# A change to a kernel

A Trainium2 kernel in Tile. Each change is traced through the code before it is run; then its result is given, and at the end why.

## The inputs

From the reference program:

~~~python
D_MODEL = 1024
BATCH = 1
SEQ = 1024
DEPTH = 1
N_META = 16
D_MIX = D_MODEL
EPS = 1e-6
DIFF_HEADS = 4
DIFF_QK_DIM = 64
DIFF_V_DIM = 2 * DIFF_QK_DIM
DIFF_WIDTH = DIFF_HEADS * DIFF_V_DIM
ATTN_BLOCK = 128
REL_BUCKETS = 32
REL_MAX_DIST = 128
HGRN_HEADS = 4
HGRN_EXPAND = 128
HGRN_WIDTH = D_MIX - DIFF_WIDTH
HGRN_HEAD_V = HGRN_WIDTH // HGRN_HEADS
HGRN_KDIM = HGRN_HEADS * HGRN_EXPAND
HGRN_CHUNK = 16
COL_SIZES = [DIFF_HEADS * 2 * DIFF_QK_DIM,
             DIFF_HEADS * 2 * DIFF_QK_DIM,
             DIFF_WIDTH,
             HGRN_KDIM,
             HGRN_KDIM,
             HGRN_WIDTH,
             HGRN_WIDTH]
IN_COLS = sum(COL_SIZES)
SPLITS = [int(s) for s in np.cumsum(COL_SIZES)[:-1]]
D_FF = 2816
CONV_WIDTH = 3
kernel_name = "hymba_diffattn_hgrn2_convffn_layer"
_drawn_inputs = setup_inputs
def setup_inputs(seed: int = 0) -> dict:
    key = jax.random.key(seed)
    ks = jax.random.split(key, 17)
    f32 = jnp.float32
    def nrm(k, shape, s):
        return jax.random.normal(k, shape, f32) * s
    def gain(k, shape):
        return 1.0 + 0.02 * jax.random.normal(k, shape, f32)
    return {
        "x": nrm(ks[0], (BATCH, SEQ, D_MODEL), 1.0),
        "meta_tokens": nrm(ks[1], (N_META, D_MODEL), 1.0),
        "rel_bias_table": nrm(ks[2], (REL_BUCKETS, DIFF_HEADS), 0.5),
        "hgrn_lb_logits": nrm(ks[3], (DEPTH + 1, HGRN_KDIM), 0.1),
        "ln_mix_pre": gain(ks[4], (DEPTH, D_MODEL)),
        "ln_mix_post": gain(ks[5], (DEPTH, D_MODEL)),
        "w_in": nrm(ks[6], (DEPTH, D_MODEL, IN_COLS), D_MODEL ** -0.5),
        "diff_lambda": nrm(ks[7], (DEPTH, 4, DIFF_QK_DIM), 0.1),
        "diff_subln": gain(ks[8], (DEPTH, DIFF_V_DIM)),
        "hgrn_gnorm": gain(ks[9], (DEPTH, HGRN_HEAD_V)),
        "w_out": nrm(ks[10], (DEPTH, D_MIX, D_MODEL), D_MIX ** -0.5),
        "ln_ffn_pre": gain(ks[11], (DEPTH, D_MODEL)),
        "ln_ffn_post": gain(ks[12], (DEPTH, D_MODEL)),
        "w_ffn_up": nrm(ks[13], (DEPTH, D_MODEL, 2 * D_FF), D_MODEL ** -0.5),
        "ffn_conv_w": nrm(ks[14], (DEPTH, CONV_WIDTH, 2 * D_FF), CONV_WIDTH ** -0.5),
        "ffn_conv_b": nrm(ks[15], (DEPTH, 2 * D_FF), 0.01),
        "w_ffn_down": nrm(ks[16], (DEPTH, D_FF, D_MODEL), D_FF ** -0.5),
    }
def setup_inputs(seed=0):
    import zlib
    import numpy as np
    out = dict(_drawn_inputs(seed))
    spreads = {}
    factors = {'ln_mix_post': 3.299,
     'diff_subln': 4.154,
     'hgrn_gnorm': 5.17,
     'ln_ffn_pre': 3.39,
     'ln_ffn_post': 4.999,
     'ffn_conv_b': 6.939}
    for name, (base, spread) in spreads.items():
        noise = np.random.default_rng([zlib.crc32(name.encode()), seed]).standard_normal(out[name].shape)
        drawn = base * np.exp(spread * noise) if base else spread * noise
        out[name] = __import__('jax').numpy.asarray(drawn.astype(out[name].dtype))
    for name, factor in factors.items():
        out[name] = (out[name] * factor).astype(out[name].dtype)
    return out
~~~

## The kernel

This version passes the check below. Parts that the changes do not touch are left out, as marked.

~~~python
import math
from contextlib import ExitStack, nullcontext
import concourse.bass as bass
import concourse.tile as tile
from concourse import mybir
from concourse._compat import with_exitstack
from concourse.masks import make_identity
F32 = mybir.dt.float32
F32R = mybir.dt.float32r
U8 = mybir.dt.uint8
AF = mybir.ActivationFunctionType
ALU = mybir.AluOpType
AX = mybir.AxisListType
PSUM = bass.MemoryType.PSUM
P = 128
META = 16
SEQ = 1024
L = META + SEQ
D = 1024
KD = D // P
DFF = 2816
NF = DFF // P
HEADS = 4
NBLK = 9
EPS = 1e-6
BIG = 9.0e18
NEG = -3.0e38
GROUPS = [(0, 3), (3, 6), (6, 9)]
WN = [258, 256]
C0 = [0, 514]
FA, FH, FO = 840, 800, 740
WR = 4
def start(i):
    return 0 if i == 0 else META + P * (i - 1)
def rows(i):
    return META if i == 0 else P
def place(t):
    return t + (0 if t < start(3) else 16)
class Ordered:
    def __init__(self, tc, engine, state):
        self.tc, self.engine, self.state = tc, engine, state
    def __getattr__(self, name):
        call = getattr(self.engine, name)
        def issue(*args, **kw):
            ins = call(*args, **kw)
            return self.tc.keep_in_program_order(ins) if self.state["ordered"] else ins
        return issue
def interleave(dense, sides, fill, lead=0):
    sides = list(sides)
    live = True
    def feed(budget):
        nonlocal live
        while live and budget > 0:
            c = next(dense, False)
            if c is False:
                live = False
            elif c is None:
                return
            else:
                budget -= c
    feed(lead)
    while sides:
        for s in list(sides):
            c = next(s, False)
            if c is False:
                sides.remove(s)
                continue
            feed(fill * (c or 1))
    feed(1e12)
@with_exitstack
def layer_kernel(ctx: ExitStack, tc: tile.TileContext, x, meta, xt, table, lbl, gpre, gpost, win,
# ... lines 72 to 74 left out
    V, A = Ordered(tc, nc.vector, state), Ordered(tc, nc.scalar, state)
    G = Ordered(tc, nc.gpsimd, state)
    T, SY = nc.tensor, nc.sync
    def pool(name, bufs, side="left", space=None):
        kw = {"side": side} if space is None else {"space": space}
        cm = tc.tile_pool(name=name, bufs=bufs, reuse_waits="tile", **kw)
        return cm, cm.__enter__()
    def close(*cms):
        for cm in cms:
            cm.__exit__(None, None, None)
# ... lines 85 to 91 left out
    def const(shape, name, dt=F32):
        return cp.tile(shape, dt, tag=name, name=name)
    ident = const([P, P], "ident")
# ... lines 95 to 110 left out
    hsc = dp.tile([SEQ, D], F32, tag="hsc", name="hsc")
    gsc = dp.tile([DFF, SEQ], F32, tag="gsc", name="gsc")
    tsc = dp.tile([4, DFF // 2, 512], F32, tag="tsc", name="tsc")
    msc = dp.tile([NBLK, P, 2, KD * P], F32, tag="msc", name="msc")
    rsc = dp.tile([HEADS, P * 384], F32, tag="rsc", name="rsc")
    def ps_in(name):
        return pp.tile([P, 512], F32, tag="ip", name=name, bufs=deep["ip"])
    def ps_m(name):
        return pp.tile([P, 512], F32, tag="m", name=name, bufs=deep["m"])
    def ps_s(name):
        return pp.tile([P, 2, 512], F32, tag="S", name=name)
    def split(hi, lo, raw, eng=None, after=None):
        A.copy(hi, raw)
        with nullcontext() if after is None else tc.issue_after(after.ins):
            low = (eng or G).tensor_tensor(lo, raw, hi.bitcast(F32), op=ALU.subtract)
        if eng in (None, G):
            lows.append(low)
        return low
    def load_split(src, name, where=None, bufs=4):
        raw = wp.tile([P, 512], F32, tag="wr", name=f"wr_{name}", bufs=WR)
        hi = (where or wp).tile([P, 512], F32R, tag="wh", name=f"wh_{name}", bufs=bufs)
        lo = (where or wp).tile([P, 512], F32R, tag="wl", name=f"wl_{name}", bufs=bufs)
        last_load.append(SY.dma_start(raw, src))
        split(hi, lo, raw)
        return hi, lo
    def rstd_of(dst, ss, n):
        A.activation(dst, ss, AF.Ln, bias=eps[: dst.shape[0]], scale=1.0 / n)
        return A.activation(dst, dst, AF.Exp, scale=-0.5)
    mx_cm, mxp = pool("mix", 1)
    MIX = {"X0": 2064, "X1": 2176, "X2": 2080}
    def mix_tile(tag, dt, name):
        return mxp.tile([P, MIX[tag]], dt, tag=tag, name=name)
    def gap(where, name, n):
        where.tile([P, n // 4], F32, tag=name, name=name, bufs=1)
    def long_tile(name):
        return mix_tile("X0", F32, name)
    def parts_tile(name):
        return mxp.tile([P, 2, 384], F32R, tag="ms", name=f"ms{name}", bufs=2)
    def parts_store(k, b0, b1, m, off):
        n = b1 - b0
        for l in range(2):
            SY.dma_start(msc[b0:b1, :, l, P * k:P * k + P].rearrange("b p c -> p b c"),
                         m[:, l, off:off + P * n].bitcast(F32).rearrange("p (b c) -> p b c", c=P))
    at_cm, atp = pool("at", 1)
    gap(atp, "edge", 64)
    ahi, alo = (atp.tile([P, KD, P * NBLK], F32R, tag=t, name=t) for t in ("ahi", "alo"))
    last_load, lows = [], []
    def down_sums():
        def quarter_of(k, r, c):
            kk = k + NF // 2 * r
            return wdown[P * kk: P * (kk + 1), 512 * c: 512 * (c + 1)]
        def add(j, k, src):
            with tc.issue_after(lows[-1].ins):
                G.dma_start(tsc[j][P * k: P * (k + 1)], src, accum_op=ALU.add, max_dma_last_dim=512)
        def copies(k):
            for j, r, c in ((0, 0, 1), (2, 1, 1), (1, 1, 1), (3, 1, 0)):
                with tc.issue_after(last_load[-1].ins):
                    SY.dma_start(tsc[j][P * k: P * (k + 1)], quarter_of(k, r, c))
        def firsts(k):
            add(0, k, quarter_of(k, 0, 0))
            add(2, k, quarter_of(k, 0, 1))
# ... lines 172 to 181 left out
    z_cm, zp = pool("pre", 2, "right")
    def load_m(m, name, where=None, bufs=4):
        return [load_split(win[m][:, 512 * c: 512 * (c + 1)], f"{name}_{c}", where, bufs) for c in range(2)]
    def proj_group(g, parts, name, evac):
        b0, b1 = GROUPS[g]
        t0, t1 = start(b0), start(b1 - 1) + P
        n = t1 - t0
        pt = ps_in(f"pi_{name}_{g}")
        for k in range(KD):
            yield from proj_step(pt[:, :n], parts, k, t0, t1, lambda: evac(g, b0, b1, t0, t1, pt[:, :n]))
    def proj_step(pt, parts, k, t0, t1, evac):
        cost = max(115.0, 0.42 * (t1 - t0))
        hi, lo = parts[k // 4]
# ... lines 195 to 204 left out
    gcol = zp.tile([P, KD], F32, tag="gcol", name="gcol", bufs=1)
    ones = zp.tile([P, P], F32, tag="ones", name="ones", bufs=1)
    G.memset(ones, 1.0)
    xr = []
    def open_xt(g):
        b0, b1 = GROUPS[g]
        w = KD * (start(b1 - 1) + P - start(b0))
        raw = mix_tile("X1", F32, "xr0") if g == 0 else zp.tile([P, w], F32, tag=f"xr{g}", name=f"xr{g}", bufs=1)
        xr.append(raw[:, :w].rearrange("p (k t) -> p k t", k=KD))
    def span(g):
        b0, b1 = GROUPS[g]
        return start(b0), start(b1 - 1) + P
    def load_xt(g, k0, k1):
        t0, t1 = span(g)
        SY.dma_start(xr[g][:, k0:k1], xt[:, KD * t0 + (t1 - t0) * k0:KD * t0 + (t1 - t0) * k1].rearrange("p (k t) -> p k t", k=k1 - k0))
    def cols(g):
        t0, t1 = span(g)
        return slice(place(t0), place(t0) + t1 - t0)
    def load_x(i):
        SY.dma_start(x_rows[i][: rows(i)], meta if i == 0 else x[P * (i - 1): P * i, :])
    def x_stat(i):
        r = rows(i)
        ss = zp.tile([P, 1], F32, tag="ss", name=f"ss{i}", bufs=3)
        A.activation(x_rows[i][:r], x_rows[i][:r], AF.Square, accum_out=ss[:r])
        rstd_of(ss[:r], ss[:r], D)
        dg = zp.tile([P, P], F32, tag="dg", name=f"dg{i}", bufs=3)
        A.mul(dg[:r, :r], ident[:r, :r], ss[:r])
        return dg
    def x_spread(g, stats):
        pt = ps_m(f"prs{g}")
        o = 0
        for i in range(*GROUPS[g]):
            r = rows(i)
            T.matmul(pt[:, o:o + r], ones[:r], stats[i][:r, :r], start=True, stop=True)
            o += r
        return pt[:, :o]
    def x_norm(g, k, pt):
        V.scalar_tensor_tensor(xr[g][:, k], xr[g][:, k], gcol[:, k:k + 1], pt, ALU.mult, ALU.mult)
    def x_hi(g, k):
        A.copy(ahi[:, k, cols(g)], xr[g][:, k])
    def x_lo(g, k, eng):
        return eng.tensor_tensor(alo[:, k, cols(g)], xr[g][:, k], ahi[:, k, cols(g)].bitcast(F32), op=ALU.subtract)
    def smalls():
        lg = zp.tile([P, 2, HEADS], F32, tag="lg", name="lg", bufs=1)
        SY.dma_start(lg, lbl)
        SY.dma_start(sub8, subln)
        V.tensor_scalar(sub8, sub8, 0.8, None, ALU.mult)
        SY.dma_start(gn, gnorm)
        SY.dma_start(cwt, cw)
        SY.dma_start(cbt, cb)
        lmx = zp.tile([P, HEADS], F32, tag="lmx", name="lmx", bufs=1)
        V.tensor_tensor(lmx, lg[:, 0], lg[:, 1], op=ALU.max)
        for l in range(2):
            V.tensor_tensor(lg[:, l], lg[:, l], lmx, op=ALU.subtract)
        A.activation(lg, lg, AF.Exp)
        V.tensor_tensor(lmx, lg[:, 0], lg[:, 1], op=ALU.add)
        V.reciprocal(lmx, lmx)
        V.tensor_tensor(lb, lg[:, 0], lmx, op=ALU.mult)
        V.tensor_scalar(omlb, lb, -1.0, 1.0, ALU.mult, ALU.add)
        V.tensor_scalar(nomlb, lb, -1.0, None, ALU.add)
    def lam_terms():
        lv = zp.tile([P, 4, 64], F32, tag="lv", name="lv", bufs=1)
        SY.dma_start(lv, lamv.to_broadcast([P, 256]))
        le = zp.tile([P, 2], F32, tag="le", name="le", bufs=1)
        for l in range(2):
            V.tensor_tensor(lv[:, 2 * l], lv[:, 2 * l], lv[:, 2 * l + 1], op=ALU.mult)
            V.reduce_sum(le[:, l:l + 1], lv[:, 2 * l], axis=AX.X)
        A.activation(le, le, AF.Exp)
        V.tensor_tensor(nlam, le[:, 1:2], le[:, 0:1], op=ALU.subtract)
        V.tensor_scalar(nlam, nlam, -(0.8 - 0.6 * math.exp(0.0)), None, ALU.add)
    def bias_tables():
        oh = zp.tile([64, 384], F32R, tag="oh", name="oh", bufs=1)
        raw = zp.tile([P, 384], F32, tag="rb", name="ohr", bufs=1)[:64]
        tb = zp.tile([64, HEADS], F32, tag="tb", name="tb", bufs=1)
        for l in range(2):
            SY.dma_start(raw[32 * l:32 * l + 32], onehot)
            SY.dma_start(tb[32 * l:32 * l + 32], table)
        tbb = zp.tile([64, HEADS, P], F32R, tag="tbb", name="tbb", bufs=1)
        A.copy(oh, raw)
        tbr = tb.rearrange("b (h o) -> b h o", o=1)
        V.tensor_copy(tbb, tbr.to_broadcast([64, HEADS, P]))
        V.tensor_tensor(tbb[32:], tbr[32:].to_broadcast([32, HEADS, P]), tbb[32:].bitcast(F32), op=ALU.subtract)
        for h in range(HEADS):
            pt = ps_m(f"pb{h}")
            T.matmul(pt[:, :384], tbb[:, h], oh, start=True, stop=True)
            rb = zp.tile([P, 384], F32, tag="rb", name=f"rb{h}", bufs=1)
            V.tensor_copy(rb, pt[:, :384])
            V.tensor_scalar(rb[:, :256], rb[:, :256], rb[:, 0:1], None, ALU.subtract)
            G.memset(rb[:, 256:], NEG)
            SY.dma_start(rsc[h].rearrange("(p c) -> p c", p=P), rb)
            yield
    def to_nat(dst, srcT, b0, b1, name):
        pt = ps_m(f"pn_{name}")
        j0 = max(b0, 1)
        off = start(j0) - start(b0)
        n = b1 - j0
        if b0 == 0:
            T.transpose(pt[:, 256:384], srcT[:, :P], ident)
        for j in range(n):
            T.transpose(pt[:, P * j: P * (j + 1)], srcT[:, off + P * j: off + P * (j + 1)], ident)
        if b0 == 0:
            A.copy(dst[:META, 0], pt[:META, 256:384])
        A.copy(dst[:, j0:b1], pt[:, : P * n].rearrange("p (j c) -> p j c", c=P))
    def sigmoid(dst, e, src):
        A.activation(e, src, AF.Exp, scale=-1.0)
        V.tensor_scalar(e, e, BIG, None, ALU.min)
        A.activation(e, e, AF.Ln, bias=one)
        A.activation(dst, e, AF.Exp, scale=-1.0)
# ... lines 313 to 316 left out
    def carried():
        tails = list(carry)
        carry.clear()
        return tails
    def hgrn_in(h):
        t = {
            "f": hp.tile([P, L], F32, tag="f", name=f"f{h}"),
            "kr": hp.tile([P, L], F32, tag="kr", name=f"kr{h}"),
            "vn": hp.tile([P, NBLK, P], F32, tag="vn", name=f"vn{h}"),
# ... lines 326 to 329 left out
        def ev_f(g, b0, b1, t0, t1, pt):
            fs = t["f"][:, t0:t1]
            sigmoid(fs, t["kr"][:, t0:t1], pt)
            A.activation(t["kr"][:, t0:t1], fs, AF.Identity, bias=omlb[:, h:h + 1], scale=nomlb[:, h:h + 1])
            A.activation(fs, fs, AF.Identity, bias=lb[:, h:h + 1], scale=omlb[:, h:h + 1])
        def ev_q(g, b0, b1, t0, t1, pt):
            A.mul(t["q"][:, t0:t1], pt, 128 ** -0.5)
        def ev_i(g, b0, b1, t0, t1, pt):
            ht = hp.tile([P, 384], F32, tag="ht", name=f"ht{h}_{g}", bufs=3)
            A.copy(ht[:, : t1 - t0], pt)
            late.append((t["vn"], ht, b0, b1, f"vh{h}_{g}"))
        def ev_g(g, b0, b1, t0, t1, pt):
            if g == 0:
                t["gate"] = hp.tile([P, L], F32, tag="gate", name=f"gate{h}")
            s = hp.tile([P, 384], F32, tag="sg", name=f"sg{h}_{g}")[:, : t1 - t0]
            sigmoid(s, s, pt)
            V.tensor_tensor(t["gate"][:, t0:t1], pt, s, op=ALU.mult)
        return t, [(16 + h, f"hf{h}", ev_f), (12 + h, f"hq{h}", ev_q), (20 + h, f"hi{h}", ev_i), (24 + h, f"hg{h}", ev_g)]
    def flush():
        while late:
            to_nat(*late.pop(0))
    def hgrn_head(t, done=None):
        h, f, kr, vn = t["h"], t["f"], t["kr"], t["vn"]
        big = range(1, NBLK)
        t1 = hp.tile([P, L // 2], F32, tag="tt", name=f"tt{h}")
        t2 = hp.tile([P, 384], F32, tag="ht", name=f"t2{h}", bufs=3)[:, : L // 4]
        tree = [f, t1, t2]
        a32 = hp.tile([P, 384], F32, tag="sg", name=f"a32{h}")[:, :256].rearrange("p (n c) -> p n c", n=8)
        def q(t0, t1_):
            return t["q"][:, t0:t1_]
        def halve(src, dst):
            pr = src.rearrange("p (b two) -> p b two", two=2)
            halved[0] = G.tensor_tensor(dst, pr[:, :, 0], pr[:, :, 1], op=ALU.mult)
        halve(f, t1)
        halve(t1, t2)
        def diag():
            pt = ps_m(f"pd{h}")
            for b in big:
                for g in range(4):
                    r0 = start(b) + 32 * g
                    T.matmul(pt[32 * g:32 * g + 32, 32 * (b - 1):32 * b], kr[:, r0:r0 + 32], q(r0, r0 + 32), start=True, stop=True)
            T.matmul(pt[:META, 256:272], kr[:, :META], q(0, META), start=True, stop=True)
            V.tensor_tensor(q(0, L), q(0, L), f, op=ALU.mult)
            V.tensor_tensor(a32, pt[:, :256].rearrange("p (n c) -> p n c", n=8),
                            ident32.rearrange("p (o c) -> p o c", o=1).to_broadcast([P, 8, 32]), op=ALU.mult)
            V.tensor_tensor(am[:META, 8, :META], pt[:META, 256:272], ident32[:META, :META], op=ALU.mult)
# ... lines 376 to 433 left out
        def chain(g):
# ... lines 435 to 437 left out
            kn = hp.tile([P, 3, P], F32, tag="ht", name=f"kn{nm}", bufs=3)
# ... lines 439 to 447 left out
            for c in range(nn):
                b = b0 + c
                ns = hp.tile([P, P], F32, tag="st", name=f"st{nm}_{c}", bufs=5)
# ... lines 451 to 484 left out
    def norm_tiles(nm):
        return (hp.tile([P, 3, P], F32, tag="on", name=f"on{nm}", bufs=2),
                hp.tile([P, 8], F32, tag="nss", name=f"nss{nm}", bufs=2))
    def normed(k, b0, src, on, ss, C, n, gain, nm, raw=None, gate=None):
# ... lines 489 to 496 left out
        pt = ps_m(f"ss{nm}")
        W = start(b0 + n - 1) + rows(b0 + n - 1) - start(b0)
# ... lines 499 to 504 left out
        else:
            V.scalar_tensor_tensor(raw, pt[:, :W], gain, gate, ALU.mult, ALU.mult)
        def halves(hi, lo, cols):
            A.copy(hi, raw[:, cols])
            V.tensor_tensor(lo, raw[:, cols], hi.bitcast(F32), op=ALU.subtract)
# ... lines 510 to 519 left out
    kl = [ap_.tile([P, L], F32R, tag=f"kl{m}", name=f"kl{m}") for m in range(2)]
    for m in range(2):
        G.memset(kl[m][64 * (1 - m): 64 * (2 - m)].bitcast(F32), 0.0)
    az = [ap_.tile([P, P], F32, tag=f"az{m}", name=f"az{m}") for m in range(2)]
    def attn_in(h):
        qs = [ap_.tile([P, L], F32R, tag=f"q{m}", name=f"q{m}_{h}") for m in range(2)]
        ks = [ap_.tile([P, L], F32R, tag=f"k{m}", name=f"k{m}_{h}") for m in range(2)]
        vn = ap_.tile([P, NBLK, P], F32, tag="avn", name=f"avn{h}")
        G.memset(vn[:, 0], 0.0)
        rr = ap_.tile([P, 256], F32, tag="rr", name=f"rr{h}")
        own = [slice(0, 64), slice(64, 128)]
        oth = [slice(64, 128), slice(0, 64)]
        def ev_q(g, b0, b1, t0, t1, pt):
            for m in range(2):
                A.mul(qs[m][own[m], t0:t1], pt[own[m]], 0.125)
            for m in range(2):
                V.scalar_tensor_tensor(qs[m][oth[m], t0:t1], pt[own[m]], 0.125, qs[m][own[m], t0:t1].bitcast(F32), ALU.mult, ALU.subtract)
        def ev_k(g, b0, b1, t0, t1, pt):
            for m in range(2):
                A.copy(ks[m][own[m], t0:t1], pt[own[m]])
            for m in range(2):
                V.tensor_tensor(kl[m][own[m], t0:t1], pt[own[m]], ks[m][own[m], t0:t1].bitcast(F32), op=ALU.subtract)
            for m in range(2):
                A.copy(ks[m][oth[m], t0:t1], ks[m][own[m], t0:t1].bitcast(F32))
        def ev_v(g, b0, b1, t0, t1, pt):
            vt = ap_.tile([P, 384], F32, tag="vt", name=f"vt{h}_{g}", bufs=1)
            A.copy(vt[:, : t1 - t0], pt)
            late.append((vn, vt, b0, b1, f"va{h}_{g}"))
        return (qs, ks, vn, rr), [(h, f"dq{h}", ev_q), (4 + h, f"dk{h}", ev_k), (8 + h, f"dv{h}", ev_v)]
    def attn(h, tens):
# ... lines 550 to 552 left out
        def scores(i):
            r = rows(i)
            q0 = start(i)
            W = q0 + r
            nm = f"{h}_{i}"
            pb = ap_.tile([P, 2, L], F32, tag="pb", name=f"pb{nm}", bufs=2)
            st = ap_.tile([P, 12], F32, tag="st", name=f"ast{nm}", bufs=3)
# ... lines 560 to 562 left out
            def qk_mm(dst, m, c0, n):
                T.matmul(dst, qs[m][:, q0:q0 + P], ks[m][:, c0:c0 + n], start=True, stop=False)
                T.matmul(dst, qs[m][:, q0:q0 + P], kl[m][:, c0:c0 + n], start=False, stop=True)
            nmx, sm, rc = st[:r, 0:2], st[:r, 2:4], st[:r, 4:5]
            if W <= 512:
                S = ps_s(f"S{nm}")
# ... lines 569 to 575 left out
            else:
                for m in range(2):
                    S = ps_s(f"S{nm}_{m}")
# ... lines 579 to 587 left out
                    else:
                        E = ps_s(f"E{nm}_{m}")[:, 0]
# ... lines 590 to 605 left out
        def values(i):
            r = rows(i)
            q0 = start(i)
            W = q0 + r
# ... lines 610 to 613 left out
            for pi, blks in enumerate(pieces):
                pt = ps_m(f"pt{nm}_{pi}")
                at = ap_.tile([P, len(blks) if pi == 2 else 4, P], F32, tag=f"at{pi // 2}", name=f"at{nm}_{pi}", bufs=2 - pi // 2)
# ... lines 617 to 629 left out
        def apply(i):
            r = rows(i)
            q0 = start(i)
            W = q0 + r
# ... lines 634 to 670 left out
        carry.append(pend.pop("tail"))
    def dense(tiles, preload=None, side=iter(())):
        parts = preload
        for idx, (m, name, evac) in enumerate(tiles):
# ... lines 675 to 678 left out
            for g in range(3):
                for step, c in enumerate(proj_group(g, parts, name, evac)):
                    if step == (8 if idx or g else 14):
                        flush()
                    yield c
            parts = nxt
    t_a, tiles = attn_in(0)
    third = [ap_.tile([P, 4, 512], F32R, tag="pb", name=f"w3{c}", bufs=2) for c in range(2)]
    slots = [t[:, D * n:D * n + D] for t in (mix_tile("X0", F32, "x0"), mix_tile("X2", F32, "x2")) for n in range(2)]
    x_rows = {0: zp.tile([P, KD * 3 * P], F32, tag="xr2", name="xm", bufs=1)[:, :D]}
    for i in range(1, NBLK):
        x_rows[i] = slots[(i - 1) % 4]
    raws, parts = {}, [[None, None] for _ in range(3)]
    def load_raw(j, c):
        if j == 2:
            raws[j, c] = zp.tile([P, 512], F32, tag=f"wv{c}", name=f"wv{c}", bufs=1)
        else:
            raws[j, c] = wp.tile([P, 512], F32, tag="wr", name=f"wr_{tiles[j][1]}_{c}", bufs=WR)
        SY.dma_start(raws[j, c], win[tiles[j][0]][:, 512 * c: 512 * (c + 1)])
    for i in (1, 2, 0):
        load_x(i)
    SY.dma_start(gcol, gpre)
    open_xt(0)
    open_xt(1)
    for c in range(2):
        load_xt(0, 4 * c, 4 * c + 4)
        for j in range(2):
            load_raw(j, c)
    for i in (3, 4):
        load_x(i)
    for c in range(2):
        load_raw(2, c)
    for c in range(2):
        load_xt(1, 4 * c, 4 * c + 4)
    for c in range(2):
        for j in range(3):
            if j < 2:
                parts[j][c] = tuple(wp.tile([P, 512], F32R, tag=t, name=f"{t}_{tiles[j][1]}_{c}", bufs=4) for t in ("wh", "wl"))
            else:
                parts[j][c] = third[c][:, 0], third[c][:, 1]
    def w_hi(j, c, eng):
        (eng.copy if eng is A else eng.tensor_copy)(parts[j][c][0], raws[j, c])
    def w_lo(j, c, eng):
        eng.tensor_tensor(parts[j][c][1], raws[j, c], parts[j][c][0].bitcast(F32), op=ALU.subtract)
    class Kinds:
        def __init__(self, j, g, bank):
            self.j, self.g = j, g
            self.t0, self.t1 = span(g)
            self.cs = cols(g)
            self.pt = bank(f"pi_{tiles[j][1]}_{g}")[:, : self.t1 - self.t0]
            self.n = 0
        def mm(self, k, w, a):
            T.matmul(self.pt, parts[self.j][k // 4][w][:, P * (k % 4): P * (k % 4 + 1)], a[:, k, self.cs],
                     start=(self.n == 0), stop=(self.n == 3 * KD - 1))
            self.n += 1
        def part(self, half, w, a):
            for k in range(4 * half, 4 * half + 4):
                self.mm(k, w, a)
        def out(self):
            tiles[self.j][2](self.g, *GROUPS[self.g], self.t0, self.t1, self.pt)
    state["ordered"] = True
    stats = {i: x_stat(i) for i in (1, 2, 0)}
    spread = {0: x_spread(0, stats)}
    for i in (5, 6):
        load_x(i)
    open_xt(2)
    for c in range(2):
        load_xt(2, 4 * c, 4 * c + 4)
    w_hi(0, 0, G)
    w_hi(1, 0, G)
    w_lo(0, 0, G)
    w_lo(1, 0, G)
    for k in range(KD):
        x_norm(0, k, spread[0])
        x_hi(0, k)
        if k == 5:
            for j in range(2):
                w_hi(j, 1, A)
    w_lo(0, 1, G)
    w_lo(1, 1, G)
    for c in range(2):
        w_hi(2, c, A)
    for k in range(KD):
        x_lo(0, k, V)
    for c in range(2):
        w_lo(2, c, G)
    for i in (3, 4, 5):
        stats[i] = x_stat(i)
    for i in (7, 8):
        load_x(i)
    dq, dk, dv = first = [Kinds(j, 0, ps_in) for j in range(3)]
    for half in range(2):
        for k in range(4 * half, 4 * half + 4):
            for kd in (dq, dk):
                kd.mm(k, 0, ahi)
    for half in range(2):
        for kd in (dq, dk):
            kd.part(half, 1, ahi)
    for half in range(2):
        dv.part(half, 0, ahi)
    for kd in (dq, dk):
        for half in range(2):
            kd.part(half, 0, alo)
    for half in range(2):
        dv.part(half, 1, ahi)
    for half in range(2):
        dv.part(half, 0, alo)
    spread[1] = x_spread(1, stats)
    for k in range(KD):
        x_norm(1, k, spread[1])
        x_hi(1, k)
        x_lo(1, k, G)
    for kd in first:
        kd.out()
    for m in range(2):
        G.memset(az[m], 0.0)
    for i in (6, 7, 8):
        stats[i] = x_stat(i)
    second = [Kinds(j, 1, ps_m) for j in range(3)]
    for k in range(KD):
        for kd in second:
            kd.mm(k, 0, ahi)
            kd.mm(k, 1, ahi)
    flush()
    smalls()
    lam_terms()
    tables = bias_tables()
    next(tables)
    for j, kd in enumerate(second):
        for half in range(2):
            kd.part(half, 0, alo)
        if j == 0:
            spread[2] = x_spread(2, stats)
    for k in range(KD):
        x_norm(2, k, spread[2])
        x_hi(2, k)
    for kd in second:
        kd.out()
    for k in range(KD):
        last_lo = x_lo(2, k, V)
    dq = Kinds(0, 2, ps_in)
    for w, a in ((0, ahi), (1, ahi), (0, alo)):
        for half in range(2):
            dq.part(half, w, a)
    dq.out()
    flush()
    state["ordered"] = False
    def head0():
        for j, (m, name, evac) in enumerate(tiles):
            if j:
                yield from proj_group(2, parts[j], name, evac)
    interleave(head0(), [tables], 2600)
# ... lines 831 to 834 left out
    mask = hp.tile([P, 5, 16], U8, tag="mask", name="mask")
    SY.dma_start(mask, masks)
    ident32 = hp.tile([P, 32], F32, tag="ident32", name="ident32")
    V.tensor_reduce(ident32, ident.rearrange("p (g j) -> p j g", g=4), axis=AX.X, op=ALU.add)
    am = hp.tile([P, NBLK, P], F32, tag="am", name="am")
# ... lines 840 to 852 left out
    y0 = yp.tile([P, NBLK, 512], F32, tag="y0", name="y0")
    ssy = yp.tile([P, NBLK, 4], F32, tag="ssy", name="ssy")
    gpo0 = yp.tile([P, 512], F32, tag="gpo0", name="gpo0")
    wo_low = {}
    def load_wo(n):
        res = []
        for k in range(KD):
            raw = wp.tile([P, 512], F32, tag="wr", name=f"wor{n}_{k}", bufs=WR)
            last_load.append(SY.dma_start(raw, wout[P * k: P * (k + 1), 512 * n: 512 * (n + 1)]))
            if n == 0 and k < 2:
                hi = wp.tile([P, 512], F32R, tag="wh", name=f"woh{n}_{k}", bufs=4)
                lo = wp.tile([P, 512], F32R, tag="wl", name=f"wol{n}_{k}", bufs=4)
            elif k < 5 if n == 0 else k > 5:
                hi, lo = (wsp.tile([P, 512], F32R, tag="wd", name=f"wo{x}{n}_{k}") for x in "hl")
            else:
                hi = wop.tile([P, 512], F32R, tag="woh", name=f"woh{n}_{k}")
                lo = wop.tile([P, 512], F32R, tag="wol", name=f"wol{n}_{k}")
# ... lines 870 to 876 left out
    def tok(i):
        return (2, 14) if i == 0 else (P, start(i))
    def out_part(m, py, wo, ks, first, last):
        r = m.shape[-1]
        for k in ks:
            hi, lo = wo[k]
            mh, ml = m[:, 0, k], m[:, 1, k]
            T.matmul(py[:r], mh, hi, start=(first and k == ks[0]), stop=False)
            yield 216
            T.matmul(py[:r], mh, lo, start=False, stop=False)
            yield 216
            T.matmul(py[:r], ml, hi, start=False, stop=(last and k == ks[-1]))
            yield 216
    def meta_part(py, wo, full):
        for k in range(KD - 1):
            hi, lo = wo[k]
            both = [(34, hi), (2, lo)]
            if k == KD - 2:
                both.reverse()
            for i, (r, w) in enumerate(both):
                T.matmul(py[:r], m0[:, 2 * k:2 * k + r], w, start=(k == 0 and i == 0), stop=(r == 34 and k == KD - 2))
                yield 216
            if k == 0 and full:
                yield from out_part(m0_7, py, wo[KD - 1:], range(1), False, False)
    SLOTS = (("X1", "X2", "mp", "X1", "X2", "mp", "X1", "X2"), ("mp", "X1", "X2", "mp", "X1", "X2", "mp", "X1"))
    def block_tile(n, i):
        tag = SLOTS[n][i - 1]
        if tag == "mp":
            return mlp.tile([P, 2, KD, P], F32R, tag="mp", name=f"mp{n}_{i}")
        return mix_tile(tag, F32R, f"mp{n}_{i}")[:, : 2 * KD * P].rearrange("p (l k t) -> p l k t", l=2, k=KD)
    def block_load(m, i, k0, k1):
        return SY.dma_start(m[:, :, k0:k1].bitcast(F32).rearrange("p l k t -> p l (k t)"), msc[i][:, :, P * k0:P * k1])
    def first_load(i):
        blocks[i] = block_tile(0, i)
        block_load(blocks[i], i, 0, 4)
        loaded[i] = block_load(blocks[i], i, 4, 7)
    def second_load(i):
        blocks[i] = block_tile(1, i)
        block_load(blocks[i], i, 0, 4)
        block_load(blocks[i], i, 4, 7 if i == 1 else 8)
# ... lines 917 to 921 left out
    def y0_gain(p):
        r = tok(p)[0]
        return G.tensor_tensor(y0[:r, p], y0[:r, p], gpo0[:r], op=ALU.mult)
    def out_last(p):
        r = tok(p)[0]
        py = ps_b(f"pz{p}")
        m = m0_7 if p == 0 else k7(p)
        for _ in out_part(m, py, wo0[KD - 1:], range(1), True, True):
            pass
        V.tensor_tensor(y0[:r, p], y0[:r, p], py[:r], op=ALU.add)
        junk = qp.tile([P, 512], F32, tag="junk", name=f"jz{p}", bufs=1)
        A.activation(junk[:r], y0[:r, p], AF.Square, accum_out=ssy[:r, p, 0:1])
        A.activation(ssy[:r, p, 0:1], ssy[:r, p, 0:1], AF.Identity, bias=eps[:r], scale=1.0 / D)
        if p < 3:
            y0_gain(p)
    def out_first():
        pys = {}
        steps = [(1, 0), (2, 0), (1, 1), (2, 1), (1, 2), (2, 2)] + [(i, c) for i in range(3, NBLK) for c in range(3)]
        KS = (range(0, 2), range(2, 4), range(4, 7))
        for i, c in steps:
# ... lines 942 to 950 left out
            if i == 4 and c == 2:
                py = ps_in("py0_0")
                yield from meta_part(py, wo0, False)
                part = ap_.tile([P, L], F32, tag="q0", name="part")[:2, :512]
# ... lines 955 to 960 left out
    def ps_b(name):
        return pp.tile([P, 512], F32, tag="b", name=name)
# ... lines 963 to 966 left out
    for p in (1, 0):
        a_cm, a2p = pool(f"a2_{p}", 1, "right")
        a_cms.append(a_cm)
        at2.append(a2p.tile([P, KD, 2 * WN[p]], F32, tag=f"at2_{p}", name=f"at2_{p}"))
# ... lines 971 to 973 left out
    def load_raw4(ft):
        raws.clear()
        for nm, m, c in (("11", ft, 0), ("22", ft + NF, 1), ("21", ft + NF, 0), ("12", ft, 1)):
            raws[nm] = swp.tile([P, 512], F32, tag="ra", name=f"ra{ft}_{nm}", bufs=5)
            with tc.issue_after(loaded[4].ins):
                SY.dma_start(raws[nm], wup[m][:, 512 * c: 512 * (c + 1)])
    def w_sum(nm, a, b, op):
        sums[nm] = wp.tile([P, 512], F32, tag="wr", name=f"ws{nm}", bufs=WR)
        G.tensor_tensor(sums[nm], a, b, op=op)
        return sums[nm]
    def prep(q):
# ... lines 985 to 1004 left out
        hi = where.tile([P, 512], F32R, tag="wh", name=f"uh{q}", bufs=4)
        lo = where.tile([P, 512], F32R, tag="wl", name=f"ul{q}", bufs=4)
# ... lines 1007 to 1009 left out
    def prep_plain():
        load_raw4(0)
        for j, nm in enumerate(("11", "12", "21", "22")):
            where = swp if j % 2 else wp
            hi = where.tile([P, 512], F32R, tag="wh", name=f"uh{nm}", bufs=4)
            lo = where.tile([P, 512], F32R, tag="wl", name=f"ul{nm}", bufs=4)
            split(hi, lo, raws[nm], G, halved[0])
            plain[nm] = (hi, lo)
    prep_plain()
    wo = load_wo(1)
    xh0 = ep.tile([P, 2 * D], F32, tag="e0", name="xh0")
    gap(ep, "gap5", 192)
    m7 = ep.tile([P, 8 * WN[0]], F32R, tag="e1", name="m7")[:, 16:].rearrange("p (b l t) -> p b l t", b=8, l=2)
# ... lines 1023 to 1027 left out
    gfb = qp.tile([P, D], F32, tag="gfb", name="gfb", bufs=1)
# ... lines 1029 to 1031 left out
    def load_xh(i):
        r = tok(i)[0]
        if i:
            xhs[i] = qp.tile([P, D], F32, tag="xh", name=f"xh{i}")
        else:
            xhs[i], xhs["sum"] = xh0[:, :D], xh0[:, D:]
        SY.dma_start(xhs[i][:r], meta[14:16, :] if i == 0 else x[P * (i - 1): P * i, :])
    def post(i, py, free=None):
# ... lines 1040 to 1045 left out
        else:
            a2 = bp.tile([P, D], F32, tag="a2", name=f"a2_{i}", bufs=1)
        tmp = qp.tile([P, 512], F32, tag="tmp", name=f"tmp{i}", bufs=1)
        junk = qp.tile([P, 512], F32, tag="junk", name=f"junk{i}", bufs=1)
# ... lines 1050 to 1052 left out
        A.activation(s1, s1, AF.Ln, bias=ssy[:r, i, 0:1], scale=1.0 / D)
        A.activation(s1, s1, AF.Exp, scale=-0.5)
# ... lines 1055 to 1072 left out
        for half in range(2):
# ... lines 1074 to 1085 left out
    def t_tiles(p, j, where, tag):
        tag, n, off = (tag + (8 * WN[p], 0)[len(tag) - 1:])[:3]
        both = where.tile([P, n], F32R, tag=tag, name=f"t{p}_{j}")[:, off:off + 8 * WN[p]].rearrange("p (a c) -> p a c", a=8)
        return both[:, 0:4], both[:, 4:8]
    def t_split(p, j, src, where, *tag):
        hi, lo = t_tiles(p, j, where, tag)
        marks["cast"] = A.copy(hi, src)
        marks["low"] = V.tensor_tensor(lo, src, hi.bitcast(F32), op=ALU.subtract)
        tt[p][j] = (hi, lo)
    def quarter(p, j):
        n = WN[p]
        a, c = {0: (0, 0), 7: (0, n), 4: (4, 0), 6: (4, n)}[j]
        return at2[p][:, a:a + 4, c:c + n]
# ... lines 1099 to 1103 left out
        V.tensor_tensor(b12, b22, b12, op=ALU.subtract)
        V.tensor_tensor(b22, b22, b11, op=ALU.subtract)
# ... lines 1106 to 1111 left out
        V.tensor_tensor(b21, b21, b22, op=ALU.subtract)
# ... lines 1113 to 1115 left out
    def run(*args):
        for _ in out_part(*args):
            pass
    def k7(i):
        return m7[:, i - 1:i].rearrange("p b l t -> p l b t")
    for i in range(1, NBLK):
        py = ps_b(f"py1_{i}")
# ... lines 1123 to 1172 left out
    def outputs(ft, p):
        if ft == 1 or ft and ft % 2 == NF % 2:
            if p == 0:
                return [dn.tile([P, 2 * WN[0]], F32, tag="gk", name=f"{t}{ft}_{p}") for t in ("ug", "uu")]
            return [dn.tile([P, 512], F32R, tag=g, name=f"{t}{ft}_{p}").bitcast(F32) for g, t in (("gh", "ug"), ("gl", "uu"))]
        return [xup.tile([P, 2 * WN[0]], F32, tag=t, name=f"{t}{ft}_{p}") for t in ("ug", "uu")]
    def conv(ft, p, side, u):
        m = ft + NF * side
        w = 2 * WN[p] - 2
        c = cv.tile([P, 514], F32, tag=f"c{side}", name=f"c{side}_{ft}_{p}", bufs=2 if side else 3)[:, :w]
        A.activation(c, u[:, 2:2 + w], AF.Identity, bias=cbt[:, m:m + 1], scale=cwt[:, m, 2:3])
        V.scalar_tensor_tensor(c, u[:, 1:1 + w], cwt[:, m, 1:2], c, ALU.mult, ALU.add)
        V.scalar_tensor_tensor(c, u[:, 0:w], cwt[:, m, 0:1], c, ALU.mult, ALU.add)
        return c
    def gated(ft, p, ug, uu):
        cg = conv(ft, p, 0, ug)
        A.activation(cg, cg, AF.Gelu_apprx_tanh)
        cu = conv(ft, p, 1, uu)
        marks["mult"] = G.tensor_tensor(cg, cg, cu, op=ALU.mult)
        marks["store"] = SY.dma_start(gsc[P * ft: P * (ft + 1), C0[p]:C0[p] + 2 * WN[p] - 2], cg)
# ... lines 1193 to 1209 left out
    def unit(ft, p, bank):
# ... lines 1211 to 1215 left out
        pair = mxp.tile([P, 768], F32, tag="ms", name=f"xu_{nm}", bufs=2)
        x1, u2 = pair[:, :n], pair[:, WN[0]:WN[0] + n]
        u3 = xup.tile([P, WN[0]], F32, tag="u3", name=f"u3_{nm}")[:, :n]
        def mm(j, pt, first):
            hi, lo = made[7 * ft + j]
            th, tl = tt[p][j]
            for k in range(4):
                s = slice(P * k, P * (k + 1))
                T.matmul(pt, hi[:, s], th[:, k], start=(first and k == 0), stop=False, skip_group_check=True)
                T.matmul(pt, hi[:, s], tl[:, k], start=False, stop=False, skip_group_check=True)
                T.matmul(pt, lo[:, s], th[:, k], start=False, stop=(k == 3), skip_group_check=True)
# ... lines 1227 to 1230 left out
        pb = bank(f"pb{nm}")[:, :n]
# ... lines 1232 to 1238 left out
        V.tensor_tensor(u3, pb, x1, op=ALU.add)
# ... lines 1240 to 1286 left out
    NH = NF // 2
    LOOK = 3
    ORDER = (1, 2, 5, 6, 3, 7, 4)
    keep, ready = {}, {}
    def g_src(k, half):
        return gsc[P * k: P * (k + 1), 512 * half: 512 * (half + 1)]
    def g_in(k, half, nm):
        t = dn.tile([P, 2 * WN[0]], F32, tag="gk", name=f"gi{nm}_{k}")[:, :512]
        SY.dma_start(t, g_src(k, half))
        return t
    def w_in(pr, k):
        t = swp.tile([P, 512], F32, tag="ra", name=f"wi{pr}_{k}", bufs=5)
        if pr in (5, 6, 7, 4):
            SY.dma_start(t, tsc[(5, 6, 7, 4).index(pr)][P * k: P * (k + 1)])
        else:
            kk, half = {1: (k, 0), 2: (k + NH, 0), 3: (k + NH, 1)}[pr]
            SY.dma_start(t, wdown[P * kk: P * (kk + 1), 512 * half: 512 * (half + 1)])
        return t
    def operands(pr, k, loaded=None):
# ... lines 1306 to 1326 left out
        gh = dn.tile([P, 512], F32R, tag="gh", name=f"gh{nm}")
        gl = dn.tile([P, 512], F32R, tag="gl", name=f"gl{nm}")
        split(gh, gl, a, V)
        wh = wp.tile([P, 512], F32R, tag="wh", name=f"wh{nm}", bufs=4)
        wl = wp.tile([P, 512], F32R, tag="wl", name=f"wl{nm}", bufs=4)
# ... lines 1332 to 1354 left out
    TAIL = 4
    keep.update({nm: fp.tile([P, NH, 512], F32, tag=nm, name=nm) for nm in ("ga", "gb", "gc", "gs")})
    c11 = fp.tile([P, 4, 512], F32, tag="c11", name="c11")
    x5 = fp.tile([P, 4, 512], F32, tag="x5", name="x5")
    gfo = fp.tile([P, D], F32, tag="gfo", name="gfo")
    ssd = fp.tile([P, 8, 2], F32, tag="ssd", name="ssd")
    x1 = ep.tile([P, 4, 512], F32, tag="e0", name="x1")
    u2 = ep.tile([P, 4, 512], F32, tag="e1", name="u2")
    SY.dma_start(gfo, gfpost.to_broadcast([P, D]))
    def sums5(k):
        SY.dma_start(keep["gc"][:, k], g_src(k, 1))
        b = g_in(k + NH, 1, "5")
        V.tensor_tensor(keep["gs"][:, k], b, keep["gc"][:, k], op=ALU.subtract)
        SY.dma_start(keep["ga"][:, k], g_src(k, 0))
# ... lines 1369 to 1372 left out
    def ahead(i):
        if i < len(steps):
            ready[i] = operands(*steps[i])
        for k in early.get(i, []):
            sums5(k)
    banks = {}
    def mms(i, m, cs=slice(0, 512)):
        pr, k = steps[i]
        gh, gl, wh, wl = ready[i]
        s = slice(P * m, P * (m + 1))
        py, wh, wl = banks[pr][m][:, cs], wh[:, cs], wl[:, cs]
        T.matmul(py, gh[:, s], wh, start=(k == 0 and pr not in (3, 7)), stop=False, skip_group_check=True)
        T.matmul(py, gh[:, s], wl, start=False, stop=False, skip_group_check=True)
        T.matmul(py, gl[:, s], wh, start=False, stop=(k == NH - 1), skip_group_check=True)
    hhs = {}
    def squares(src, m, c):
        sq = wp.tile([P, 512], F32, tag="wr", name=f"sq{m}_{c}", bufs=WR)
        A.activation(sq, src, AF.Square, accum_out=ssd[:, m, c:c + 1])
    def rstd(m, c):
        s_ = ssd[:, m, c:c + 1]
        A.activation(s_, s_, AF.Ln, bias=ssd[:, m, 1 - c:2 - c], scale=1.0 / D)
        A.activation(s_, s_, AF.Exp, scale=-0.5)
        return s_
    def as_bias(m, c):
        s_ = ssd[:, m, c:c + 1]
        A.activation(s_, s_, AF.Identity, bias=eps, scale=1.0 / D)
    def evac(pr, m, py):
# ... lines 1400 to 1410 left out
        elif pr == 3:
# ... lines 1412 to 1415 left out
            hh = fp.tile([P, D], F32, tag="hh", name=f"hh{m}", bufs=2)
# ... lines 1417 to 1439 left out
    def last_rows():
        parts = slice(0, 256), slice(256, 512)
        part = ssd[:, 0, 0:1]
        s_ = ssd[:, 7, 0:1]
        for q, cs in enumerate(parts):
# ... lines 1445 to 1448 left out
            sq = wp.tile([P, 512], F32, tag="wr", name=f"sq7_{2 + q}", bufs=WR)
# ... lines 1450 to 1462 left out
    for i, (pr, k) in enumerate(steps):
        ahead(i + LOOK)
        if k == 0:
# ... lines 1466 to 1468 left out
            if pr == 4:
                hh4 = fp.tile([P, 4, D], F32, tag="gs", name="hh4")
# ... lines 1471 to 1485 left out
_NAMES = ["x", "meta", "xt", "table", "lbl", "gpre", "gpost", "win", "lamv", "subln", "gnorm", "wout",
# ... lines 1487 to 1489 left out
    def c(a):
        return np.ascontiguousarray(a)
# ... lines 1492 to 1528 left out
def kernel(**inputs):
# ... lines 1530 to 1535 left out
    for name in _NAMES:
        a = arrays[name]
        feed[f"in_{name}_dram"] = a
        args.append(nc.dram_tensor(f"in_{name}_dram", a.shape, mybir.dt.from_np(a.dtype), kind="ExternalInput").ap())
    args.append(nc.dram_tensor("out_0_dram", (SEQ, D), F32, kind="ExternalOutput").ap())
# ... lines 1541 to 1545 left out
~~~

## The check

Each version is built for the chip and then run in the instruction-level simulator with its race detector on. The run must end, and the outputs must be finite and agree with the reference within bounds. A version can fail by a data race, a semaphore race, a deadlock, NaN or inf, wrong values, a read of memory that it has not written, or a refusal by the build. The simulator fills memory that was never written with NaN and refuses most reads of bytes that still belong to an earlier tile. Tile gives a tile its slot at its first write; tiles of one tag take their slots in the order in which the code first writes them, while other ready work may be reordered; a deadlock over slots is found when the kernel is built.

## Change 1, to the kernel above

~~~diff
--- before.py
+++ after.py
@@ -222,14 +222,25 @@
         return slice(place(t0), place(t0) + t1 - t0)
     def load_x(i):
         SY.dma_start(x_rows[i][: rows(i)], meta if i == 0 else x[P * (i - 1): P * i, :])
-    def x_stat(i):
-        r = rows(i)
-        ss = zp.tile([P, 1], F32, tag="ss", name=f"ss{i}", bufs=3)
-        A.activation(x_rows[i][:r], x_rows[i][:r], AF.Square, accum_out=ss[:r])
-        rstd_of(ss[:r], ss[:r], D)
-        dg = zp.tile([P, P], F32, tag="dg", name=f"dg{i}", bufs=3)
-        A.mul(dg[:r, :r], ident[:r, :r], ss[:r])
-        return dg
+    def x_stats(g, on_vector=()):
+        blks = range(*GROUPS[g])
+        ss = zp.tile([P, 3], F32, tag="ss", name=f"ss{g}", bufs=3)
+        if g == 0:
+            V.memset(ss, 1.0)
+        for c, i in sorted(enumerate(blks), key=lambda b: b[1] == 0):
+            r = rows(i)
+            if i in on_vector:
+                V.tensor_tensor(x_rows[i][:r], x_rows[i][:r], x_rows[i][:r], op=ALU.mult)
+                V.reduce_sum(ss[:r, c:c + 1], x_rows[i][:r], axis=AX.X)
+            else:
+                A.activation(x_rows[i][:r], x_rows[i][:r], AF.Square, accum_out=ss[:r, c:c + 1])
+        rstd_of(ss, ss, D)
+        res = {}
+        for c, i in enumerate(blks):
+            r = rows(i)
+            res[i] = zp.tile([P, P], F32, tag="dg", name=f"dg{i}", bufs=3)
+            V.tensor_scalar(res[i][:r, :r], ident[:r, :r], ss[:r, c:c + 1], None, ALU.mult)
+        return res
     def x_spread(g, stats):
         pt = ps_m(f"prs{g}")
         o = 0
@@ -239,9 +250,9 @@
             o += r
         return pt[:, :o]
     def x_norm(g, k, pt):
-        V.scalar_tensor_tensor(xr[g][:, k], xr[g][:, k], gcol[:, k:k + 1], pt, ALU.mult, ALU.mult)
+        return V.scalar_tensor_tensor(xr[g][:, k], xr[g][:, k], gcol[:, k:k + 1], pt, ALU.mult, ALU.mult)
     def x_hi(g, k):
-        A.copy(ahi[:, k, cols(g)], xr[g][:, k])
+        return A.copy(ahi[:, k, cols(g)], xr[g][:, k])
     def x_lo(g, k, eng):
         return eng.tensor_tensor(alo[:, k, cols(g)], xr[g][:, k], ahi[:, k, cols(g)].bitcast(F32), op=ALU.subtract)
     def smalls():
@@ -272,27 +283,29 @@
         A.activation(le, le, AF.Exp)
         V.tensor_tensor(nlam, le[:, 1:2], le[:, 0:1], op=ALU.subtract)
         V.tensor_scalar(nlam, nlam, -(0.8 - 0.6 * math.exp(0.0)), None, ALU.add)
-    def bias_tables():
+    def bias_loads():
         oh = zp.tile([64, 384], F32R, tag="oh", name="oh", bufs=1)
         raw = zp.tile([P, 384], F32, tag="rb", name="ohr", bufs=1)[:64]
         tb = zp.tile([64, HEADS], F32, tag="tb", name="tb", bufs=1)
         for l in range(2):
             SY.dma_start(raw[32 * l:32 * l + 32], onehot)
             SY.dma_start(tb[32 * l:32 * l + 32], table)
+        return oh, raw, tb
+    def bias_casts(oh, raw, tb):
         tbb = zp.tile([64, HEADS, P], F32R, tag="tbb", name="tbb", bufs=1)
         A.copy(oh, raw)
         tbr = tb.rearrange("b (h o) -> b h o", o=1)
         V.tensor_copy(tbb, tbr.to_broadcast([64, HEADS, P]))
         V.tensor_tensor(tbb[32:], tbr[32:].to_broadcast([32, HEADS, P]), tbb[32:].bitcast(F32), op=ALU.subtract)
-        for h in range(HEADS):
-            pt = ps_m(f"pb{h}")
-            T.matmul(pt[:, :384], tbb[:, h], oh, start=True, stop=True)
-            rb = zp.tile([P, 384], F32, tag="rb", name=f"rb{h}", bufs=1)
-            V.tensor_copy(rb, pt[:, :384])
-            V.tensor_scalar(rb[:, :256], rb[:, :256], rb[:, 0:1], None, ALU.subtract)
-            G.memset(rb[:, 256:], NEG)
-            SY.dma_start(rsc[h].rearrange("(p c) -> p c", p=P), rb)
-            yield
+        return tbb, oh
+    def bias_table(h, tbb, oh):
+        pt = ps_m(f"pb{h}")
+        T.matmul(pt[:, :384], tbb[:, h], oh, start=True, stop=True)
+        rb = zp.tile([P, 512], F32, tag=f"wv{h}", name=f"rb{h}", bufs=1)[:, :384] if h < 2 else zp.tile([P, 384], F32, tag="rb", name=f"rb{h}", bufs=1)
+        V.tensor_copy(rb, pt[:, :384])
+        V.tensor_scalar(rb[:, :256], rb[:, :256], rb[:, 0:1], None, ALU.subtract)
+        V.memset(rb[:, 256:], NEG)
+        SY.dma_start(rsc[h].rearrange("(p c) -> p c", p=P), rb)
     def to_nat(dst, srcT, b0, b1, name):
         pt = ps_m(f"pn_{name}")
         j0 = max(b0, 1)
@@ -685,9 +698,10 @@
     t_a, tiles = attn_in(0)
     third = [ap_.tile([P, 4, 512], F32R, tag="pb", name=f"w3{c}", bufs=2) for c in range(2)]
     slots = [t[:, D * n:D * n + D] for t in (mix_tile("X0", F32, "x0"), mix_tile("X2", F32, "x2")) for n in range(2)]
-    x_rows = {0: zp.tile([P, KD * 3 * P], F32, tag="xr2", name="xm", bufs=1)[:, :D]}
-    for i in range(1, NBLK):
-        x_rows[i] = slots[(i - 1) % 4]
+    spare = zp.tile([P, KD * 3 * P], F32, tag="xr2", name="xm", bufs=1)
+    x_rows = {0: spare[:, :D], 5: spare[:, D:2 * D]}
+    for n, i in enumerate((1, 2, 3, 4, 6, 7, 8)):
+        x_rows[i] = slots[n % 4]
     raws, parts = {}, [[None, None] for _ in range(3)]
     def load_raw(j, c):
         if j == 2:
@@ -697,17 +711,18 @@
         SY.dma_start(raws[j, c], win[tiles[j][0]][:, 512 * c: 512 * (c + 1)])
     for i in (1, 2, 0):
         load_x(i)
-    SY.dma_start(gcol, gpre)
     open_xt(0)
     open_xt(1)
-    for c in range(2):
-        load_xt(0, 4 * c, 4 * c + 4)
-        for j in range(2):
-            load_raw(j, c)
-    for i in (3, 4):
+    load_raw(0, 0)
+    load_xt(0, 0, 4)
+    SY.dma_start(gcol, gpre)
+    load_raw(1, 0)
+    load_xt(0, 4, 8)
+    for j, c in ((0, 1), (1, 1), (2, 0), (2, 1)):
+        load_raw(j, c)
+    for i in (3, 4, 5):
         load_x(i)
-    for c in range(2):
-        load_raw(2, c)
+    bias = bias_loads()
     for c in range(2):
         load_xt(1, 4 * c, 4 * c + 4)
     for c in range(2):
@@ -737,23 +752,21 @@
         def out(self):
             tiles[self.j][2](self.g, *GROUPS[self.g], self.t0, self.t1, self.pt)
     state["ordered"] = True
-    stats = {i: x_stat(i) for i in (1, 2, 0)}
+    stats = x_stats(0, (0,))
     spread = {0: x_spread(0, stats)}
-    for i in (5, 6):
+    for i in (6, 7):
         load_x(i)
-    open_xt(2)
-    for c in range(2):
-        load_xt(2, 4 * c, 4 * c + 4)
     w_hi(0, 0, G)
+    w_lo(0, 0, G)
     w_hi(1, 0, G)
-    w_lo(0, 0, G)
     w_lo(1, 0, G)
     for k in range(KD):
         x_norm(0, k, spread[0])
         x_hi(0, k)
+        if k == 3:
+            w_hi(0, 1, A)
         if k == 5:
-            for j in range(2):
-                w_hi(j, 1, A)
+            w_hi(1, 1, A)
     w_lo(0, 1, G)
     w_lo(1, 1, G)
     for c in range(2):
@@ -762,18 +775,24 @@
         x_lo(0, k, V)
     for c in range(2):
         w_lo(2, c, G)
-    for i in (3, 4, 5):
-        stats[i] = x_stat(i)
-    for i in (7, 8):
-        load_x(i)
+    for m in range(2):
+        G.memset(az[m], 0.0)
+    tbb = bias_casts(*bias)
+    stats = x_stats(1)
+    open_xt(2)
+    for c in range(2):
+        load_xt(2, 4 * c, 4 * c + 4)
+    load_x(8)
     dq, dk, dv = first = [Kinds(j, 0, ps_in) for j in range(3)]
-    for half in range(2):
-        for k in range(4 * half, 4 * half + 4):
-            for kd in (dq, dk):
-                kd.mm(k, 0, ahi)
-    for half in range(2):
+    for k in range(4):
         for kd in (dq, dk):
-            kd.part(half, 1, ahi)
+            kd.mm(k, 0, ahi)
+            kd.mm(k, 1, ahi)
+    for k in range(4, KD):
+        for kd in (dq, dk):
+            kd.mm(k, 0, ahi)
+    for kd in (dq, dk):
+        kd.part(1, 1, ahi)
     for half in range(2):
         dv.part(half, 0, ahi)
     for kd in (dq, dk):
@@ -788,46 +807,46 @@
         x_norm(1, k, spread[1])
         x_hi(1, k)
         x_lo(1, k, G)
+    stats = x_stats(2)
     for kd in first:
         kd.out()
-    for m in range(2):
-        G.memset(az[m], 0.0)
-    for i in (6, 7, 8):
-        stats[i] = x_stat(i)
     second = [Kinds(j, 1, ps_m) for j in range(3)]
     for k in range(KD):
         for kd in second:
             kd.mm(k, 0, ahi)
             kd.mm(k, 1, ahi)
+    for h in range(2):
+        bias_table(h, *tbb)
+    spread[2] = x_spread(2, stats)
+    for k in range(KD):
+        last_norm = x_norm(2, k, spread[2])
+        last_hi = x_hi(2, k)
+        x_lo(2, k, G)
     flush()
-    smalls()
-    lam_terms()
-    tables = bias_tables()
-    next(tables)
-    for j, kd in enumerate(second):
+    for kd in second:
         for half in range(2):
             kd.part(half, 0, alo)
-        if j == 0:
-            spread[2] = x_spread(2, stats)
+        kd.out()
+    dq, dk, dv = [Kinds(j, 2, ps_in) for j in range(3)]
     for k in range(KD):
-        x_norm(2, k, spread[2])
-        x_hi(2, k)
-    for kd in second:
+        for kd in (dq, dk):
+            kd.mm(k, 0, ahi)
+            kd.mm(k, 1, ahi)
+    for h in range(2, HEADS):
+        bias_table(h, *tbb)
+    flush()
+    for kd in (dq, dk):
+        for half in range(2):
+            kd.part(half, 0, alo)
         kd.out()
-    for k in range(KD):
-        last_lo = x_lo(2, k, V)
-    dq = Kinds(0, 2, ps_in)
     for w, a in ((0, ahi), (1, ahi), (0, alo)):
         for half in range(2):
-            dq.part(half, w, a)
-    dq.out()
-    flush()
+            dv.part(half, w, a)
+    dv.out()
     state["ordered"] = False
-    def head0():
-        for j, (m, name, evac) in enumerate(tiles):
-            if j:
-                yield from proj_group(2, parts[j], name, evac)
-    interleave(head0(), [tables], 2600)
+    with tc.issue_after(last_norm.ins), tc.issue_after(last_hi.ins):
+        smalls()
+        lam_terms()
     close(z_cm, p_cm)
     p_cm, pp = pool("ps", 2, space=PSUM)
     deep.update(ip=2, m=2)
~~~

### Trace

1. Diff inventory, in order.
 - `x_stat` becomes `x_stats(g, on_vector)`: one `ss` [P,3] per group (`zp` tag "ss", 3 bufs) and three `dg` tiles (3 bufs). The scaling of `ident` moves from ScalarE to VectorE.
 - `x_norm` and `x_hi` now return their instruction.
 - `bias_tables` is split into `bias_loads`, `bias_casts` and `bias_table`. `rb0` and `rb1` use tags "wv0" and "wv1", `rb2` and `rb3` use "rb", and the NEG memset moves to V.
 - `spare` (tag "xr2") holds block rows 0 and 5; the other blocks map to four slots by a new enumeration.
 - Load order changes: `gcol`, raw weights, block 5 and the bias inputs.
 - Casts are reordered, `az` memsets and `bias_casts` come earlier, and `open_xt(2)` comes after `x_stats(1)`.
 - The matmul orders of `first` change. Group 2 is done by three `Kinds` on `ps_in`, with `x_lo(2)` on G.
 - `last_lo`, `head0` and the `interleave` call go. `smalls` and `lam_terms` run last under two `issue_after` blocks.

2. Does `rstd_of(ss, ss, D)` read unwritten bytes? For g=0, `V.memset(ss, 1.0)` fills all 3 columns. The sort key gives (1,1), (2,2), (0,0): ScalarE writes columns 1 and 2 on 128 rows, and V writes column 0 on 16 rows. Rows 16 to 127 of column 0 stay at 1.0, so Ln and Exp are finite. For g=1 and g=2 every block has 128 rows and all three columns are written by `accum_out`. Bias `eps[:128]` is [P,1]. No NaN source.

3. Operand legality of the VectorE path. `V.tensor_tensor(x_rows[0][:16], same, same)` starts all operands at partition 0. An elementwise output exactly over its input reads each element before writing it, and `tensor_tensor` has no two-port mode according to the Trainium skill's VectorE page. `reduce_sum` then reads it after a tracked write. `V.tensor_scalar(res[i][:r,:r], ident[:r,:r], ss[:r,c:c+1], None, ALU.mult)` has a [P,1] fp32 scalar and fp32 data, which is legal. The pointer scalar is written by ScalarE, and Tile adds that wait.

4. `dg` slots. Group 0 writes dg0, dg1, dg2 (dg0 only [:16,:16]), and `x_spread` reads `stats[i][:r,:r]`, exactly those bytes. dg3 to dg5 wait for the spread-0 matmuls, and dg6 to dg8 for the spread-1 matmuls. In the code `spread[1] = x_spread(1, stats)` stands before `stats = x_stats(2)`, so the rebinding loses no key: {0,1,2}, {3,4,5}, {6,7,8}.

5. Row buffers. The enumeration gives 1→slot 0, 2→1, 3→2, 4→3, 6→0, 7→1, 8→2. Loads 6 and 7 are traced after `x_stats(0)` has read blocks 1 and 2. Load 8 is traced after `x_stats(1)` has read block 3. Each slice is 1024 words of a tile of at least 2064.

6. Could `open_xt(2)` take "xr2" while block 5 is live? `spare` is 3072 words; rows 0 and 5 take 0:1024 and 1024:2048. Their last accesses are in `x_stats(0)` and `x_stats(1)`. The first write of the new `xr2` is `load_xt(2, ...)`, traced after both, so it waits for the release. Those accesses need only loads 0, 3, 4 and 5, all traced earlier on SY. Load 8 behind the waiting transfer needs nothing from it, so there is no cycle.

7. Weight staging. "wr" has WR = 4 slots and gets (0,0), (1,0), (0,1), (1,1), all four fitting at once. G runs hi00, lo00, hi10, lo10. `w_hi(0,1,A)` comes at k=3 and `w_hi(1,1,A)` at k=5, both before `w_lo(0,1,G)` and `w_lo(1,1,G)`. Every lo reads a hi already traced.

8. Bias tables. "rb" order is `ohr`, `rb2`, `rb3`. `A.copy(oh, raw)` is the last reader of `ohr`, traced before `rb2`. `rb3` waits for the store of `rb2`, which needs only V results. `rb0` and `rb1` take wv0 and wv1, whose last readers `w_lo(2, c, G)` are earlier. Is [:, :384] of [P,512] right for `rsc[h]`? It is [128,384] on both sides. `V.tensor_copy` fills all 384 columns before the subtract and the memset of 256:. `bias_casts` returns `(tbb, oh)`, matching `bias_table(h, *tbb)`.

9. Accumulation counts, stop at n = 23. First dq: k 0-3 gives 8, k 4-7 gives 4, `part(1,1)` gives 4, alo gives 8, total 24. dv: 8+8+8. Second: 16+8. Third dq and dk: 16+8; dv: 24. Each group owns its bank, so one group's start flag clears no bits of another. The pairs are hi·hi, lo·hi and hi·lo for every k. Group 2 columns are 672 to 1056 of 1152, the same as `x_hi(2)` and `x_lo(2)` write.

10. PSUM slots: do three held "m" banks starve the rest? `second` holds 3 until its `out`. In that window pb0, pb1, prs2 and the flush tile pass one after another. The initial `deep` is left out, but the old order also needed a fourth "m" bank with `second` open (flush, pb0, prs2), so one rotating bank exists. V evacuates pb0 and then pb1, `x_norm(2)` frees prs2, and `A.copy` in `to_nat` frees the flush tile. None of these waits for `second`. Group 2 takes 3 "ip" banks, the number `first` used, after `first` was read out.

11. Ordered queues against those waits. V: norms 1, dg6-8, outs of `first`, pb0, pb1, norms 2, outs of `second`, pb2, pb3, outs of group 2. A: hi 1, statistics 2, outs of `first`, hi 2, flush copies, outs of `second`, flush copies, outs of group 2. G: lo 1, then lo 2. Each depends only on earlier entries, on DMAs traced earlier, or on matmuls whose inputs are earlier. No cycle appears.

12. `vt` has bufs=1. vt0 is written by dv's first `out` and read by the first `flush()` before vt1. vt1 is read by the second flush before vt2. vt2 stays in `late`, as group 2's did after `head0`; it lives in `ap_`, not in the closed `zp`, and "late" is emptied by the flush in `dense`.

13. `smalls` and `lam_terms` at the end: does a printed reader come sooner? `lb`, `omlb`, `nlam`, `sub8`, `gn`, `cwt` and `cbt` serve the HGRN, attention and conv code later. Group 2's evacuations use only 0.125, copies and subtractions. The `issue_after` edges point at older V and A instructions and cannot loop. `gcol` has its own load before any `x_norm`.

14. `last_lo` disappears. No printed line reads it; the left-out parts cannot be judged, and the verdict does not rest on them. Space: `ss` grows by 8 bytes a row, and the rest reuses existing tags.

15. Weighing: no fault was found in the printed lines. The riskiest new access is block 5 in `spare`, closed by `open_xt(2)` and its loads standing after `stats = x_stats(1)`. Next is `rb0`/`rb1` in the wv slots, closed by the earlier `w_lo(2, c, G)`. The forecast is that the version passes.

Verdict before the run: it passes the check (chance of passing: 85 in 100).

### Result

The version passed the check. It also gave the right result on a Trainium2 chip.

## Why change 1 passed

A near version read memory that it had not written, or went out of bounds:

~~~text
RuntimeError: Attempt to read data for sbuf tensor az0_116 (id: 25) accessed memory that's partially uninitialized
~~~

From that version to this one:

~~~diff
--- before.py
+++ after.py
@@ -251,7 +251,7 @@
         return pt[:, :o]
     def x_norm(g, k, pt):
-        V.scalar_tensor_tensor(xr[g][:, k], xr[g][:, k], gcol[:, k:k + 1], pt, ALU.mult, ALU.mult)
+        return V.scalar_tensor_tensor(xr[g][:, k], xr[g][:, k], gcol[:, k:k + 1], pt, ALU.mult, ALU.mult)
     def x_hi(g, k):
-        A.copy(ahi[:, k, cols(g)], xr[g][:, k])
+        return A.copy(ahi[:, k, cols(g)], xr[g][:, k])
     def x_lo(g, k, eng):
         return eng.tensor_tensor(alo[:, k, cols(g)], xr[g][:, k], ahi[:, k, cols(g)].bitcast(F32), op=ALU.subtract)
@@ -776,4 +776,6 @@
     for c in range(2):
         w_lo(2, c, G)
+    for m in range(2):
+        G.memset(az[m], 0.0)
     tbb = bias_casts(*bias)
     stats = x_stats(1)
@@ -818,7 +820,7 @@
     spread[2] = x_spread(2, stats)
     for k in range(KD):
-        x_norm(2, k, spread[2])
-        x_hi(2, k)
-        last_lo = x_lo(2, k, G)
+        last_norm = x_norm(2, k, spread[2])
+        last_hi = x_hi(2, k)
+        x_lo(2, k, G)
     flush()
     for kd in second:
@@ -843,5 +845,5 @@
     dv.out()
     state["ordered"] = False
-    with tc.issue_after(last_lo.ins):
+    with tc.issue_after(last_norm.ins), tc.issue_after(last_hi.ins):
         smalls()
         lam_terms()
~~~

The easiest place to break was the clearing of `az`. Change 1 deletes `for m in range(2): G.memset(az[m], 0.0)` after `kd.out()`, and puts the same pair of lines before `tbb = bias_casts(*bias)`. Both tiles `az0` and `az1` are `[P, P]`, and the memset covers all of each.

The near version lacks that pair. Its run stops on a read of `az0_116` that is "partially uninitialized", so some bytes of the tile had been written and others read without a writer. Likely the attention code writes part of each tile and counts on the rest being zero; those lines are left out, and the message does not name the reading instruction. The other differing lines return instructions and change the `issue_after` anchors. None of them writes `az`.

The rule comes from the check and the message: most reads need an earlier write of every byte that they read. In the passing version the full memset precedes the attention head in the code, and Tile orders the tracked accesses. The remaining reuse also holds: block 5 in `spare` is read by `x_stats(1)` before `load_xt(2, ...)` writes the new `xr2`, and `w_lo(2, c, G)` reads the `wv` tiles before `rb0` and `rb1` are written there.

The trace in hindsight. The forecast was right, by steps 4 to 11, which close the new buffer reuse and the queues. The memset that the near version lacks appears only in step 1, as "`az` memsets", and no later step closes it.

Step 6 is false in "Those accesses need only loads 0, 3, 4 and 5". `x_stats(1)` also follows, on the ordered ScalarE queue, statistics that need loads 1 and 2, casts of the raw weights, `x_hi(0, k)` and `A.copy(oh, raw)`. All those loads still precede `load_xt(2, ...)`, so no cycle follows.

Step 10 infers the unseen `deep` value from the old order; the run settles that doubt. Steps 12 and 14 touch left-out lines, and the build and run settle those as well. The 8 bytes in step 14 count one `ss` tile; the tag has three slots, so the unpadded growth is 24 bytes a row.

To carry over. When a change moves or deletes the memset of a tile whose readers are elsewhere, check that a full write of that tile still stands before its first reader.
